# A change to a kernel

A Trainium2 kernel in Tile. Each change is traced through the code before it is run; then its result is given, and at the end why.

## The inputs

From the reference program:

~~~python
D_MODEL = 1024
BATCH = 1
SEQ = 1024
DEPTH = 1
N_ATT_HEADS = 8
ATT_HEAD_DIM = 64
ATT_WIDTH = N_ATT_HEADS * ATT_HEAD_DIM
KV_LATENT = 128
IDX_HEADS = 4
IDX_DIM = 64
TOPK_MAX = 256
Q_BLOCK = 128
N_MLP_GROUPS = 8
MLP_GROUP_DIM = 64
MLP_WIDTH = N_MLP_GROUPS * MLP_GROUP_DIM
CHUNK = 128
MIX_WIDTH = ATT_WIDTH + MLP_WIDTH
D_FF = 2816
DEEPNORM_ALPHA = float((2 * DEPTH) ** 0.25)
DEEPNORM_BETA = float((8 * DEPTH) ** -0.25)
LN_EPS = 1e-5
IN_COLS = ATT_WIDTH + KV_LATENT + IDX_HEADS * IDX_DIM + IDX_DIM + IDX_HEADS + 2 * MLP_WIDTH
SPLITS = tuple(np.cumsum([ATT_WIDTH, KV_LATENT, IDX_HEADS * IDX_DIM, IDX_DIM, IDX_HEADS]).tolist())
kernel_name = "hybrid_dsa_gmlp_macaron_deepnorm"
_first_inputs = setup_inputs
_narrow_inputs = setup_inputs
~~~

The reference program's inputs, by name, type and shape:

~~~text
x: float32 [1, 1024, 1024]
ffn1_w1: float32 [1, 1024, 2816]
ffn1_w3: float32 [1, 1024, 2816]
ffn1_w2: float32 [1, 2816, 1024]
ln1_g: float32 [1, 1024]
ln1_b: float32 [1, 1024]
w_in: float32 [1, 1024, 1988]
kv_norm_g: float32 [1, 128]
w_uk: float32 [1, 8, 128, 64]
w_uv: float32 [1, 8, 128, 64]
gmlp_ln_g: float32 [1, 512]
gmlp_ln_b: float32 [1, 512]
gmlp_ws: float32 [1, 8, 128, 128]
gmlp_bs: float32 [1, 8, 128]
w_out: float32 [1, 1024, 1024]
ln2_g: float32 [1, 1024]
ln2_b: float32 [1, 1024]
ffn2_w1: float32 [1, 1024, 2816]
ffn2_w3: float32 [1, 1024, 2816]
ffn2_w2: float32 [1, 2816, 1024]
ln3_g: float32 [1, 1024]
ln3_b: float32 [1, 1024]
~~~

## The kernel

This version passes the check below.

~~~python
from contextlib import ExitStack
import concourse.bass as bass
import concourse.tile as tile
from concourse import mybir
from concourse.masks import make_identity
F32 = mybir.dt.float32
F32R = mybir.dt.float32r
I32 = mybir.dt.int32
BF16 = mybir.dt.bfloat16
AF = mybir.ActivationFunctionType
ALU = mybir.AluOpType
AX = mybir.AxisListType
P = 128
T = 1024
D = 1024
KD = D // P
NT = T // P
HALF = 512
DFF = 2816
NF = DFF // P
NH = 8
EPS = 1e-5
BIG = float(2 ** 100)
ALPHA = float(2 ** 0.25)
N_PAGES = 21
N_W = 12
N_RAW = 3
class Net:
    def __init__(self, ctx, nc, tc, ins, out):
        self.nc, self.tc, self.ins, self.out = nc, tc, ins, out
        pool = lambda name, **kw: ctx.enter_context(tc.tile_pool(name=name, **kw))
        self.const = pool("const", bufs=1)
        self.big = pool("big", bufs=1)
        self.work = pool("work", bufs=1)
        self.psum = pool("psum", bufs=1, space=bass.MemoryType.PSUM)
        self.dram = pool("dram", bufs=1, space=bass.MemoryType.DRAM)
        self.n = 0
        self.ident = self.const.tile([P, P], F32, tag="ident", name="ident")
        make_identity(nc, self.ident)
        self.act_hi = self.big.tile([P, NT, KD, P], F32R, tag="ahi", name="act_hi")
        self.act_lo = self.big.tile([P, NT, KD, P], F32R, tag="alo", name="act_lo")
    def name(self, s):
        self.n += 1
        return f"{s}_{self.n}"
    def page(self, s, shape=(P, 1024), dt=F32):
        return self.work.tile(list(shape), dt, tag="page", bufs=N_PAGES, name=self.name(s))
    def wpage(self, s, shape=(P, 1024)):
        return self.work.tile(list(shape), F32R, tag="w", bufs=N_W, name=self.name(s))
    def raw(self, s, shape=(P, 1024)):
        return self.work.tile(list(shape), F32, tag="raw", bufs=N_RAW, name=self.name(s))
    def tmp(self, s, shape=(P, HALF), dt=F32):
        return self.work.tile(list(shape), dt, tag="tmp", bufs=5, name=self.name(s))
    def small(self, s, w):
        return self.work.tile([P, w], F32, tag=f"s{w}", bufs=16 if w == 1 else 6, name=self.name(s))
    def flags(self, n):
        return self.tmp("flags", (P, 1024), BF16)[:, :n]
    def bank(self, s):
        return self.psum.tile([P, HALF], F32, tag="one", bufs=4, name=self.name(s))
    def banks(self, s):
        return self.psum.tile([P, 2 * HALF], F32, tag="two", bufs=2, name=self.name(s))
    def split(self, src, hi, lo, eng=None):
        nc = self.nc
        nc.scalar.activation(hi, src, AF.Copy)
        (eng or nc.vector).tensor_tensor(lo, src, hi.bitcast(F32), ALU.subtract)
    def load_w(self, src, s, shape=(P, 1024), eng=None):
        raw = self.raw(s, shape)
        self.nc.sync.dma_start(raw, src)
        hi, lo = self.wpage(s + "h", shape), self.wpage(s + "l", shape)
        self.split(raw, hi, lo, eng)
        return hi, lo
    def mm3(self, out, a, b, start, stop):
        mm = self.nc.tensor.matmul
        mm(out, a[0], b[0], start=start, stop=False)
        mm(out, a[0], b[1], start=False, stop=False)
        mm(out, a[1], b[0], start=False, stop=stop)
    def act_cols(self, h, k):
        s = slice(4 * h, 4 * h + 4)
        return self.act_hi[:, s, k, :], self.act_lo[:, s, k, :]
    def act_tile(self, t, k):
        return self.act_hi[:, t, k, :], self.act_lo[:, t, k, :]
    def rsqrt(self, y, v, scale, eps):
        V = self.nc.vector
        w = v.shape[-1]
        h, t, i = (self.small("rs", w) for _ in range(3))
        V.tensor_scalar(t, v, float(scale), float(eps), ALU.mult, ALU.add)
        V.tensor_scalar(h, t, -0.5, None, ALU.mult)
        V.tensor_scalar(i.bitcast(I32), t.bitcast(I32), 1, None, ALU.logical_shift_right)
        V.tensor_scalar(y.bitcast(I32), i.bitcast(I32), -1, 0x5F3759DF, ALU.mult, ALU.add)
        for _ in range(3):
            V.tensor_tensor(t, y, y, ALU.mult)
            V.tensor_tensor(t, t, h, ALU.mult)
            V.scalar_tensor_tensor(y, t, 1.5, y, ALU.add, ALU.mult)
    def layernorm(self, dst, src, g, b, spread=False):
        nc, V = self.nc, self.nc.vector
        n = src.shape[-1]
        c = n // HALF
        st = self.small("st", 6 * c)
        for j in range(c):
            V.bn_stats(st[:, 6 * j : 6 * j + 6], src[:, j * HALF : (j + 1) * HALF])
        mv, rs = self.small("mv", 2), self.small("rstd", 1)
        V.bn_aggr(mv, st)
        self.rsqrt(rs, mv[:, 1:2], 1.0, EPS)
        if spread:
            nm = self.small("nm", 1)
            V.scalar_tensor_tensor(nm, mv[:, 0:1], -1.0, rs, ALU.mult, ALU.mult)
            for j in range(c):
                s = slice(j * HALF, (j + 1) * HALF)
                nc.scalar.activation(dst[:, s], src[:, s], AF.Identity, bias=nm, scale=rs)
                nc.gpsimd.tensor_tensor(dst[:, s], dst[:, s], g[:, s], ALU.mult)
                (V if spread == "add" else nc.gpsimd).tensor_tensor(dst[:, s], dst[:, s], b[:, s], ALU.add)
            return
        V.scalar_tensor_tensor(dst, src, mv[:, 0:1], g, ALU.subtract, ALU.mult)
        V.scalar_tensor_tensor(dst, dst, rs, b, ALU.mult, ALU.add)
    def rows(self, name):
        src = self.ins[name]
        n = src.shape[-1]
        t = self.page(name, (P, n))
        self.nc.sync.dma_start(t, src.partition_broadcast(P))
        return t
    def to_act(self, t, src):
        for q in range(2):
            ps = self.bank("tr")
            for j in range(4):
                k = 4 * q + j
                self.nc.tensor.transpose(ps[:, j * P : (j + 1) * P], src[:, k * P : (k + 1) * P], self.ident)
            ps = ps.rearrange("p (k c) -> p k c", k=4)
            self.split(ps, self.act_hi[:, t, 4 * q : 4 * q + 4, :], self.act_lo[:, t, 4 * q : 4 * q + 4, :])
    def ffn(self, w13, w2, begin, load_acc, norm, after):
        nc = self.nc
        G = 2
        NG = NF // G
        L = NG - 1
        W13, W2, H, acc = {}, {}, {}, []
        def load13(f, j):
            W13[f, j] = self.load_w(w13[f, :, j], "w13", (P, KD, P))
        def load2(g):
            for f in range(g * G, g * G + G):
                W2[f] = self.load_w(w2[f], "w2")
        def p1(f, h):
            ps = self.banks("ab")
            for j in range(2):
                o = ps[:, j * HALF : (j + 1) * HALF]
                for k in range(KD):
                    w = W13[f, j]
                    self.mm3(o, (w[0][:, k], w[1][:, k]), self.act_cols(h, k), k == 0, k == KD - 1)
            s = self.tmp("s")
            nc.scalar.activation(s, ps[:, :HALF], AF.Silu)
            nc.vector.tensor_tensor(s, s, ps[:, HALF:], ALU.mult)
            hh = self.page("h", (P, 2, HALF), F32R)
            self.split(s, hh[:, 0], hh[:, 1])
            H[f, h] = hh
        def p2(groups, t):
            h = t // 4
            fs = [f for g in groups for f in range(g * G, g * G + G)]
            tl = slice((t % 4) * P, (t % 4) * P + P)
            for mh in range(2):
                ms = slice(mh * HALF, (mh + 1) * HALF)
                ps = self.bank("y")
                for f in fs:
                    hh, w = H[f, h], W2[f]
                    self.mm3(ps, (hh[:, 0, tl], hh[:, 1, tl]), (w[0][:, ms], w[1][:, ms]), f == fs[0], f == fs[-1])
                nc.vector.scalar_tensor_tensor(acc[t][:, ms], ps, 0.5, acc[t][:, ms], ALU.mult, ALU.add)
        half = lambda h: range(4 * h, 4 * h + 4)
        load13(0, 0)
        begin(0)
        load13(0, 1)
        load13(1, 0)
        load13(1, 1)
        for g in range(L):
            f0 = g * G
            p1(f0, 0)
            if g == 0:
                begin(1)
            p1(f0 + 1, 0)
            if g == 0:
                acc.extend(load_acc())
            for t in half(1) if g else ():
                p2([g - 1], t)
            load2(g)
            p1(f0, 1)
            p1(f0 + 1, 1)
            for f in range(f0 + G, f0 + 2 * G):
                for j in range(2):
                    load13(f, j)
            for t in half(0) if g < L - 1 else ():
                p2([g], t)
        f0 = L * G
        p1(f0, 0)
        p1(f0, 1)
        load2(L)
        p1(f0 + 1, 0)
        for t in half(0):
            p2([L - 1, L], t)
            norm(t, acc[t])
        p1(f0 + 1, 1)
        for t in half(1):
            p2([L - 1, L], t)
            norm(t, acc[t])
            for u in {4: (0, 1), 5: (2,), 6: (3,)}.get(t, ()):
                after(u, acc[u])
        return [lambda t=t: after(t, acc[t]) for t in half(1)]
    def load_x(self, h):
        for k in range(KD):
            r = self.page("xT", (P, HALF))
            self.nc.sync.dma_start(r, self.ins["xT"][k * P : (k + 1) * P, h * HALF : (h + 1) * HALF])
            s = slice(4 * h, 4 * h + 4)
            self.split(r.rearrange("p (t c) -> p t c", t=4), self.act_hi[:, s, k, :], self.act_lo[:, s, k, :])
    def load_acc(self, src):
        acc = []
        for t in range(NT):
            a = self.page("xacc")
            self.nc.sync.dma_start(a, src[t * P : (t + 1) * P, :])
            self.nc.scalar.activation(a, a, AF.Copy, scale=ALPHA)
            acc.append(a)
        return acc
    def mixer_consts(self):
        nc, ins = self.nc, self.ins
        c = self.const
        self.kvg = c.tile([P, P], F32, tag="kvg", name="kvg")
        nc.sync.dma_start(self.kvg, ins["kv_norm_g"].partition_broadcast(P))
        self.bs = c.tile([P, NH], F32, tag="bs", name="bs")
        nc.sync.dma_start(self.bs, ins["bsT"])
        self.wi = c.tile([P, NT, 4], F32, tag="wi", name="wi")
    def gate_consts(self):
        nc, ins = self.nc, self.ins
        raw = self.raw("ws", (P, NH, P))
        nc.sync.dma_start(raw, ins["wsT"])
        nc.gpsimd.affine_select(
            out=raw, in_=raw, pattern=[[0, NH], [1, P]], compare_op=ALU.is_ge, fill=0.0, base=0, channel_multiplier=-1
        )
        self.ws = self.wpage("wsh", (P, NH, P)), self.wpage("wsl", (P, NH, P))
        self.split(raw, *self.ws)
        self.glg = self.page("glg", (P, 2, HALF))
        nc.sync.dma_start(self.glg[:, 0], ins["gmlp_ln_g"].partition_broadcast(P))
        nc.sync.dma_start(self.glg[:, 1], ins["gmlp_ln_b"].partition_broadcast(P))
    def w_uk(self):
        nc, ins = self.nc, self.ins
        raw = self.raw("wuk", (P, NH, P))
        nc.sync.dma_start(raw, ins["w_ukT"])
        nc.scalar.activation(raw, raw, AF.Copy, scale=0.125)
        self.wuk = self.wpage("wukh", (P, NH, P)), self.wpage("wukl", (P, NH, P))
        self.split(raw, *self.wuk)
    def w_uv(self):
        nc = self.nc
        raw = self.raw("wuv", (P, 4, 2, 64))
        nc.sync.dma_start(raw, self.ins["w_uvT"])
        hi, lo = self.wpage("wuvh", (P, 4, 2, P)), self.wpage("wuvl", (P, 4, 2, P))
        nc.gpsimd.memset(hi.bitcast(F32), 0.0)
        nc.gpsimd.memset(lo.bitcast(F32), 0.0)
        for j in range(2):
            s = slice(64 * j, 64 * j + 64)
            self.split(raw[:, :, j], hi[:, :, j, s], lo[:, :, j, s])
        self.wuv = hi, lo
    def load_t(self, i):
        return self.load_w(self.ins["w_inT"][i], "wT", (P, KD, P), self.nc.gpsimd)
    def proj_t(self, w, t0, n):
        ps = self.bank("pT")[:, : n * P]
        for k in range(KD):
            x = self.act_hi[:, t0 : t0 + n, k, :], self.act_lo[:, t0 : t0 + n, k, :]
            self.mm3(ps, (w[0][:, k], w[1][:, k]), x, k == 0, k == KD - 1)
        return ps
    def piece(self, src):
        w = src.shape[-1]
        ws = [self.load_w(src[j], "wN", (P, 2, w), self.nc.gpsimd) for j in range(4)]
        for t in range(NT):
            ps = self.bank("pN")[:, :w]
            for k in range(KD):
                u = ws[k // 2]
                self.mm3(ps, self.act_tile(t, k), (u[0][:, k % 2], u[1][:, k % 2]), k == 0, k == KD - 1)
            yield t, ps
    def stack(self, dst, ps, lo, s):
        nc = self.nc
        for j in range(2):
            r = slice(64 * j, 64 * j + 64)
            nc.scalar.activation(dst[j][r, s], ps[r], AF.Copy)
            nc.vector.tensor_tensor(lo[r, s], ps[r], dst[j][r, s].bitcast(F32), ALU.subtract)
        for j in range(2):
            nc.gpsimd.dma_start(dst[j][64 - 64 * j : 128 - 64 * j, s], lo[64 * j : 64 * j + 64, s])
    def mm2(self, out, a, b):
        self.nc.tensor.matmul(out, a, b[0], start=True, stop=False)
        self.nc.tensor.matmul(out, a, b[1], start=False, stop=True)
    def indexer_operands(self, tail):
        self.ki = self.page("kih", dt=F32R), self.page("kil", dt=F32R)
        self.qi = [self.page("qi", dt=F32R) for _ in range(4)]
        lo = [self.page("qil", dt=F32R) for _ in range(2)]
        ws = [self.load_t(i) for i in (6, 4, 5)]
        for h in range(2):
            for i, w in enumerate(ws):
                t0 = 4 if h else 2 if i else 0
                n = 4 * h + 4 - t0
                ps = self.proj_t(w, t0, n)
                s = slice(t0 * P, (t0 + n) * P)
                if i:
                    self.stack(self.qi[2 * i - 2 : 2 * i], ps, lo[i - 1], s)
                else:
                    self.split(ps, self.ki[0][:, s], self.ki[1][:, s])
            for f in tail if h == 0 else ():
                f()
    def latent(self, craw):
        nc, V = self.nc, self.nc.vector
        ms, rs = self.small("ms", NT), self.small("crs", NT)
        for t in range(NT):
            st, mv = self.small("st", 6), self.small("mv", 2)
            V.bn_stats(st, craw[:, t])
            V.bn_aggr(mv, st)
            V.scalar_tensor_tensor(ms[:, t : t + 1], mv[:, 0:1], mv[:, 0:1], mv[:, 1:2], ALU.mult, ALU.add)
        self.rsqrt(rs, ms, 1.0, EPS)
        for t in range(NT):
            V.scalar_tensor_tensor(craw[:, t], craw[:, t], rs[:, t : t + 1], self.kvg, ALU.mult, ALU.mult)
        self.c = self.page("ch", (P, NT, P), F32R), self.page("cl", (P, NT, P), F32R)
        self.split(craw, *self.c)
        self.cT = self.page("cTh", dt=F32R), self.page("cTl", dt=F32R)
        for q in range(2):
            ps = self.bank("tr")
            for j in range(4):
                nc.tensor.transpose(ps[:, j * P : (j + 1) * P], craw[:, 4 * q + j], self.ident)
            s = slice(q * HALF, (q + 1) * HALF)
            self.split(ps, self.cT[0][:, s], self.cT[1][:, s])
    @staticmethod
    def chunks(s):
        return (1, max(s, 256)) if s <= HALF else (2, s // 2)
    def scores(self, i):
        nc = self.nc
        s = (i + 1) * P
        n, w = self.chunks(s)
        dst = self.score[i]
        tl = slice(i * P, (i + 1) * P)
        for h in range(4):
            ps = self.banks("lg")
            for j in range(n):
                ks = slice(j * w, (j + 1) * w)
                self.mm2(ps[:, j * HALF : j * HALF + w], self.qi[h][:, tl], (self.ki[0][:, ks], self.ki[1][:, ks]))
            rl = self.page("relu")[:, :s]
            view = ps.rearrange("p (j c) -> p j c", j=2)[:, :n, :w]
            nc.scalar.activation(rl.rearrange("p (j c) -> p j c", j=n), view, AF.Relu)
            wi = self.wi[:, i, h : h + 1]
            if h == 0:
                nc.vector.tensor_scalar(dst, rl, wi, None, ALU.mult)
            else:
                nc.vector.scalar_tensor_tensor(dst, rl, wi, dst, ALU.mult, ALU.add)
        nc.gpsimd.affine_select(
            out=dst[:, i * P :], in_=dst[:, i * P :], pattern=[[-1, P]], compare_op=ALU.is_ge, fill=-3.0e38, base=0, channel_multiplier=1
        )
    def topk(self, blocks, n_act):
        nc, V = self.nc, self.nc.vector
        w = len(blocks)
        tag = f"tk{blocks[0]}"
        val, fa, fb, d, m, thr, fn, need = (self.const.tile([P, w], F32, tag=f"{tag}{n}", name=f"{tag}{n}") for n in range(8))
        di, mi, fni = d.bitcast(I32), m.bitcast(I32), fn.bitcast(I32)
        for j, i in enumerate(blocks):
            nc.gpsimd.memset(thr[:, j : j + 1], float((i + 1) * P - (512 if j < n_act else 256)))
        def below(f, j):
            s = self.score[blocks[j]]
            V.tensor_scalar(self.flags(s.shape[-1]), s, f, None, ALU.is_lt, ALU.add, accum_out=val[:, j : j + 1])
        def count(f):
            for j, i in enumerate(blocks):
                fj = 0.0 if f is None else f[:, j : j + 1]
                if j < n_act:
                    s = self.score[i]
                    out = self.flags(s.shape[-1])
                    nc.scalar.activation(out, s, AF.Sign, bias=fj, scale=-1.0, accum_out=val[:, j : j + 1])
                else:
                    below(fj, j)
            V.tensor_tensor(di, val, thr, ALU.is_gt)
        count(None)
        V.tensor_scalar(mi, di, -1.0, None, ALU.mult)
        V.tensor_scalar(fa.bitcast(I32), mi, 1 << 30, None, ALU.bitwise_xor)
        yield
        for b in range(30, -1, -1):
            V.tensor_scalar(fni, fa.bitcast(I32), (1 << b) >> 1, None, ALU.bitwise_xor)
            count(fa)
            V.scalar_tensor_tensor(fb.bitcast(I32), di, b, fni, ALU.logical_shift_left, ALU.bitwise_xor)
            fa, fb = fb, fa
            yield
        if n_act:
            c = slice(0, n_act)
            fi = fa.bitcast(I32)[:, c]
            V.tensor_scalar(mi[:, c], mi[:, c], 1, None, ALU.bitwise_or)
            V.tensor_tensor(fni[:, c], fi, mi[:, c], ALU.add)
            for j in range(n_act):
                below(fn[:, j : j + 1], j)
            V.tensor_scalar(val[:, c], val[:, c], -256.0, None, ALU.add)
            V.tensor_tensor(di[:, c], val[:, c], thr[:, c], ALU.is_le)
            V.tensor_scalar(di[:, c], di[:, c], -1.0, None, ALU.mult)
            V.tensor_tensor(di[:, c], di[:, c], mi[:, c], ALU.bitwise_and)
            V.tensor_tensor(fi, fi, di[:, c], ALU.add)
            yield
        if 3 in blocks:
            b1, b2 = (self.page("bias", (P, 2048), BF16) for _ in range(2))
            self.bias.update({3: b1[:, :512], 4: b1[:, 512:1152], 5: b1[:, 1152:1920], 6: b2[:, :896], 7: b2[:, 896:1920]})
        for j, i in enumerate(blocks):
            s = self.score[i]
            n = s.shape[-1]
            t = fa[:, j : j + 1]
            V.tensor_scalar(self.flags(n), s, t, 256.0, ALU.is_gt, ALU.subtract, accum_out=need[:, j : j + 1])
            eq = self.flags(n)
            rank = self.page("rank")[:, :n]
            V.tensor_scalar(eq, s, t, None, ALU.is_equal)
            V.tensor_tensor_scan(rank, eq, eq, 0.0, ALU.add, ALU.max)
            V.scalar_tensor_tensor(eq, rank, need[:, j : j + 1], eq, ALU.is_gt, ALU.mult)
            V.scalar_tensor_tensor(eq, s, t, eq, ALU.is_lt, ALU.add)
            V.tensor_scalar(self.bias[i], eq, -BIG, None, ALU.mult)
            yield
    def pump(self, n):
        for _ in range(n):
            for g in list(self.bg):
                try:
                    next(g)
                except StopIteration:
                    self.bg.remove(g)
    def gate_norm(self, h):
        nc = self.nc
        vn = [[self.page("vn", (P, 4, 256), F32R) for _ in range(2)] for _ in range(2)]
        for t in range(4 * h, 4 * h + 4):
            v = self.v[t // 2][:, t % 2]
            self.layernorm(v, v, self.glg[:, 0], self.glg[:, 1], True)
            for q in range(2):
                self.split(v[:, q * 256 : q * 256 + 256], vn[q][0][:, t % 4], vn[q][1][:, t % 4], nc.gpsimd)
        return vn
    def gate(self, vn):
        nc = self.nc
        for q in range(2):
            sv = self.page("sv", (P, 4, 256))
            for gg in range(4):
                g = 4 * q + gg
                ps = self.bank("sv")[:, :256]
                s = slice(gg * 64, gg * 64 + 64)
                self.mm3(ps, (self.ws[0][:, g], self.ws[1][:, g]), (vn[q][0][:, :, s], vn[q][1][:, :, s]), True, True)
                nc.scalar.activation(
                    sv[:, :, s], ps.rearrange("p (c d) -> p c d", c=4), AF.Identity, bias=self.bs[:, g : g + 1]
                )
            self.sv.append(sv)
    def gated(self, t, ps, u0):
        nc = self.nc
        V = nc.gpsimd
        u = self.tmp("u", (P, 384))
        nc.scalar.activation(u, ps, AF.Gelu_apprx_tanh)
        s0, s1 = self.sv[2 * (t // 4)][:, t % 4], self.sv[2 * (t // 4) + 1][:, t % 4]
        gm = self.tmp("gm")
        V.tensor_tensor(gm[:, 0:128], u0[:, t], s0[:, 0:128], ALU.mult)
        V.tensor_tensor(gm[:, 128:256], u[:, 0:128], s0[:, 128:256], ALU.mult)
        V.tensor_tensor(gm[:, 256:512], u[:, 128:384], s1, ALU.mult)
        return gm
    def to_gmT(self, t, gm):
        nc = self.nc
        if t % 2 == 0:
            self.gmT.append((self.page("gmh", (P, 2, 4, P), F32R), self.page("gml", (P, 2, 4, P), F32R)))
        hi, lo = self.gmT[-1]
        pt = self.bank("tr")
        for j in range(4):
            nc.tensor.transpose(pt[:, j * P : (j + 1) * P], gm[:, j * P : (j + 1) * P], self.ident)
        self.split(pt.rearrange("p (j c) -> p j c", j=4), hi[:, t % 2], lo[:, t % 2])
    def load_wout(self, part):
        return [self.load_w(self.ins["w_out"][part * 4 + k], "wo", eng=self.nc.gpsimd) for k in range(4)]
    def wout(self, wo, lhs, x, scale):
        for mh in range(2):
            ms = slice(mh * HALF, (mh + 1) * HALF)
            ps = self.bank("y")
            for k in range(4):
                self.mm3(ps, lhs(k), (wo[k][0][:, ms], wo[k][1][:, ms]), k == 0, k == 3)
            self.nc.vector.scalar_tensor_tensor(x[:, ms], x[:, ms], scale, ps, ALU.mult, ALU.add)
    def q_abs(self, between):
        q = []
        for j in range(4):
            w = self.load_t(j)
            two = [self.page("q", dt=F32R) for _ in range(2)]
            lo = self.page("ql", dt=F32R)
            for h in range(2):
                self.stack(two, self.proj_t(w, 4 * h, 4), lo, slice(h * HALF, (h + 1) * HALF))
            q.extend(two)
            between()
        self.w_uk()
        for h in range(2):
            for head in range(NH):
                ps = self.bank("qa")
                u = [x[:, head] for x in self.wuk]
                qh = q[head][:, h * HALF : (h + 1) * HALF]
                self.nc.tensor.matmul(ps, u[0], qh, start=True, stop=False)
                self.nc.tensor.matmul(ps, u[1], qh, start=False, stop=True)
                s = slice(4 * h, 4 * h + 4)
                self.split(ps.rearrange("p (t c) -> p t c", t=4), self.act_hi[:, s, head, :], self.act_lo[:, s, head, :])
    def softmax(self, i, head):
        nc, V = self.nc, self.nc.vector
        s = (i + 1) * P
        n, w = self.chunks(s)
        ps = self.banks("sc")
        for j in range(n):
            ks = slice(j * w, (j + 1) * w)
            self.mm3(ps[:, j * HALF : j * HALF + w], self.act_tile(i, head), (self.cT[0][:, ks], self.cT[1][:, ks]), True, True)
        if head % 4 < 2:
            p = self.page("p")
        else:
            p = self.work.tile([P, 1024], F32, tag="w", bufs=N_W, name=self.name("p"))
        m, l = self.small("m", 1), self.small("l", 1)
        view = ps.rearrange("p (j c) -> p j c", j=2)[:, :n, :w]
        pv = p[:, : n * w].rearrange("p (j c) -> p j c", j=n)
        bv = self.bias[i].rearrange("p (j c) -> p j c", j=n)
        V.tensor_tensor_reduce(pv, view, bv, 1.0, -3.0e38, ALU.add, ALU.max, m)
        V.tensor_scalar(m, m, -1.0, None, ALU.mult)
        p = p[:, :s]
        nc.scalar.activation(p, p, AF.Exp, bias=m, accum_out=l)
        V.reciprocal(l, l)
        nc.gpsimd.tensor_scalar(p, p, l, 0.0, ALU.mult, ALU.add)
        return p
    def attend(self, i, hg, ps4, olat):
        nc = self.nc
        o = self.bank("ol")
        for j in range(i + 1):
            pt = self.bank("tr")
            for hh in range(4):
                nc.tensor.transpose(pt[:, hh * P : (hh + 1) * P], ps4[hh][:, j * P : (j + 1) * P], self.ident)
            pT = self.page("pT", (P, 2, HALF), F32R)
            self.split(pt, pT[:, 0], pT[:, 1])
            self.mm3(o, (self.c[0][:, j], self.c[1][:, j]), (pT[:, 0], pT[:, 1]), j == 0, j == i)
        o = o.rearrange("p (h c) -> p h c", h=4)
        self.split(o, olat[0][:, :, i % 2], olat[1][:, :, i % 2])
    def attention(self, wo, x1, norm, after):
        nc = self.nc
        ready, olat, attT, later = {}, {}, {}, []
        def values(job):
            pair, hg, b = job
            if b == 0:
                olat[pair, hg] = [self.page("ol", (P, 4, 2, P), F32R) for _ in range(2)]
            self.attend(2 * pair + b, hg, ready.pop(job), olat[pair, hg])
        def heads(pair, hg):
            if hg == 0:
                attT[pair] = [self.page("at", (P, 4, 2, P), F32R) for _ in range(2)]
            at = attT[pair]
            for jj in range(2):
                ps = self.bank("at")[:, :256]
                for e in range(2):
                    w = [x[:, 2 * hg + jj, e] for x in self.wuv]
                    o = [x[:, 2 * jj + e] for x in olat[pair, hg]]
                    self.mm3(ps, w, o, e == 0, e == 1)
                ps = ps.rearrange("p (b c) -> p b c", b=2)
                self.split(ps, at[0][:, 2 * hg + jj], at[1][:, 2 * hg + jj])
        def outputs(pair):
            for b in range(2):
                t = 2 * pair + b
                x = self.raw("xr")
                nc.sync.dma_start(x, x1[t * P : (t + 1) * P, :])
                at = attT[pair]
                self.wout(wo, lambda k: (at[0][:, k, b], at[1][:, k, b]), x, 1.0)
                norm(t, x)
                later.append([2, lambda t=t, x=x: after(t, x)])
        prev = None
        for job in [(pair, hg, b) for pair in range(4) for hg in range(2) for b in range(2)]:
            pair, hg, b = job
            ready[job] = [self.softmax(2 * pair + b, 4 * hg + hh) for hh in range(4)]
            for l in later:
                l[0] -= 1
            while later and later[0][0] <= 0:
                later.pop(0)[1]()
            if prev:
                values(prev)
                if prev[2]:
                    heads(*prev[:2])
                if prev[1:] == (1, 1):
                    outputs(prev[0])
            prev = job
        values(prev)
        heads(*prev[:2])
        outputs(prev[0])
        return [f for _, f in later]
    def mixer(self, x1, tail, norm, after):
        nc, ins = self.nc, self.ins
        self.mixer_consts()
        self.indexer_operands(tail)
        self.v = [self.page("v", (P, 2, HALF)) for _ in range(4)]
        craw = self.page("c", (P, NT, P))
        for t, ps in self.piece(ins["w_inA"]):
            nc.scalar.activation(craw[:, t], ps[:, 0:128], AF.Copy)
            nc.scalar.activation(self.wi[:, t], ps[:, 128:132], AF.Copy, scale=0.0625)
            nc.scalar.activation(self.v[t // 2][:, t % 2, 0:252], ps[:, 132:384], AF.Gelu_apprx_tanh)
        pg = [self.page("score") for _ in range(5)]
        self.score = {7: pg[0], 6: pg[1][:, :896], 5: pg[2][:, :768], 4: pg[3][:, :640], 2: pg[3][:, 640:], 3: pg[4][:, :512]}
        b0 = self.const.tile([P, 896], BF16, tag="bias", name="bias")
        self.bias = {0: b0[:, :256], 1: b0[:, 256:512], 2: b0[:, 512:]}
        for i in range(2):
            nc.gpsimd.memset(self.bias[i], 0.0)
            nc.gpsimd.affine_select(
                out=self.bias[i], in_=self.bias[i], pattern=[[-1, 256]], compare_op=ALU.is_ge, fill=-BIG, base=i * P, channel_multiplier=1
            )
        for i in (2, 3, 4, 5, 6, 7):
            self.scores(i)
        self.bg = [self.topk([2, 3], 1), self.topk([6, 5, 7, 4], 2)]
        u0 = self.page("u0", (P, NT, P))
        self.gate_consts()
        self.sv, self.gmT = [], []
        for t, ps in self.piece(ins["w_inB"]):
            nc.scalar.activation(self.v[t // 2][:, t % 2, 252:512], ps[:, 0:260], AF.Gelu_apprx_tanh)
            nc.scalar.activation(u0[:, t], ps[:, 260:388], AF.Gelu_apprx_tanh)
            if t == 3:
                vn = self.gate_norm(0)
            self.pump(1)
        self.gate(vn)
        gm = []
        for t, ps in self.piece(ins["w_inC"]):
            if t == 0:
                vn = self.gate_norm(1)
            gm.append(self.gated(t, ps, u0))
            if t:
                self.to_gmT(t - 1, gm[t - 1])
            if t == 3:
                self.gate(vn)
            self.pump(2)
        self.to_gmT(7, gm[7])
        wo = self.load_wout(1)
        for t in range(NT):
            x = self.page("xr")
            nc.sync.dma_start(x, x1[t * P : (t + 1) * P, :])
            hi, lo = self.gmT[t // 2]
            self.wout(wo, lambda k: (hi[:, t % 2, k], lo[:, t % 2, k]), x, ALPHA)
            nc.sync.dma_start(x1[t * P : (t + 1) * P, :], x)
            self.pump(2)
        self.q_abs(lambda: self.pump(2))
        self.pump(1000)
        self.latent(craw)
        self.w_uv()
        wo = self.load_wout(0)
        return self.attention(wo, x1, norm, after)
    def run(self):
        nc, ins = self.nc, self.ins
        x1 = self.dram.tile([T, D], F32, tag="x1", name="x1_spill")
        x2 = self.dram.tile([T, D], F32, tag="x2", name="x2_spill")
        gb = {}
        def normed(n, dst, spread):
            def norm(t, x):
                if n not in gb:
                    gb[n] = self.rows(f"ln{n}_g"), self.rows(f"ln{n}_b")
                self.layernorm(x, x, *gb[n], spread if n < 3 or t < 7 else False)
                nc.sync.dma_start(dst[t * P : (t + 1) * P, :], x)
            return norm
        tail = self.ffn(ins["ffn1_w13"], ins["ffn1_w2"], self.load_x, lambda: self.load_acc(ins["x"]), normed(1, x1, "add"), self.to_act)
        tail = self.mixer(x1, tail, normed(2, x2, True), self.to_act)
        def begin(h):
            for f in tail if h else ():
                f()
        self.ffn(ins["ffn2_w13"], ins["ffn2_w2"], begin, lambda: self.load_acc(x2), normed(3, self.out[0], "add"), lambda t, x: None)
def layouts(i):
    import numpy as np
    c = np.ascontiguousarray
    a = {}
    x = i["x"][0]
    a["x"], a["xT"] = c(x), c(x.T)
    for f in ("ffn1", "ffn2"):
        w = np.stack([i[f + "_w1"][0], i[f + "_w3"][0]])
        a[f + "_w13"] = c(w.reshape(2, KD, P, NF, P).transpose(3, 2, 0, 1, 4))
        a[f + "_w2"] = c(i[f + "_w2"][0].reshape(NF, P, D))
    for n in ("ln1", "ln2", "ln3"):
        a[n + "_g"], a[n + "_b"] = c(i[n + "_g"][0]), c(i[n + "_b"][0])
    w = i["w_in"][0]
    cols = lambda lo, n: w[:, lo : lo + n]
    q, lat, qi, ki, wi, u, v = (cols(o, n) for o, n in ((0, 512), (512, 128), (640, 256), (896, 64), (960, 4), (964, 512), (1476, 512)))
    wt = np.concatenate([q, qi, ki, ki], 1)
    a["w_inT"] = c(wt.reshape(KD, P, 7, P).transpose(2, 1, 0, 3))
    for n, p in (("A", [lat, wi, v[:, :252]]), ("B", [v[:, 252:], u[:, :128]]), ("C", [u[:, 128:]])):
        a["w_in" + n] = c(np.concatenate(p, 1).reshape(4, 2, P, -1).transpose(0, 2, 1, 3))
    a["kv_norm_g"] = c(i["kv_norm_g"][0])
    a["gmlp_ln_g"], a["gmlp_ln_b"] = c(i["gmlp_ln_g"][0]), c(i["gmlp_ln_b"][0])
    a["bsT"] = c(i["gmlp_bs"][0].T)
    a["wsT"] = c(i["gmlp_ws"][0].transpose(2, 0, 1))
    uk = i["w_uk"][0].transpose(2, 0, 1)
    a["w_ukT"] = c(np.concatenate([uk, uk], 0))
    a["w_uvT"] = c(i["w_uv"][0].transpose(1, 0, 2).reshape(P, 4, 2, 64))
    a["w_out"] = c(i["w_out"][0].reshape(KD, P, D))
    return a
def program(nc, shapes):
    ins = {n: nc.dram_tensor(f"in_{n}_dram", s, F32, kind="ExternalInput").ap() for n, s in shapes.items()}
    out = nc.dram_tensor("out_0_dram", (1, T, D), F32, kind="ExternalOutput").ap()
    with tile.TileContext(nc) as tc, ExitStack() as ctx:
        Net(ctx, nc, tc, ins, out).run()
def kernel(**inputs):
    import numpy as np
    import concourse.bacc as bacc
    from concourse.bass_utils import run_bass_kernel_spmd
    arrays = layouts({n: np.asarray(v) for n, v in inputs.items()})
    nc = bacc.Bacc("TRN2", target_bir_lowering=False, num_devices=1, dynamic_dma_scratch_size=1024)
    program(nc, {n: v.shape for n, v in arrays.items()})
    r = run_bass_kernel_spmd(nc, [{f"in_{n}_dram": v for n, v in arrays.items()}], core_ids=[0])
    return r.results[0]["out_0_dram"]
~~~

## The check

Each version is built for the chip and then run in the instruction-level simulator with its race detector on. The run must end, and the outputs must be finite and agree with the reference within bounds. A version can fail by a data race, a semaphore race, a deadlock, NaN or inf, wrong values, a read of memory that it has not written, or a refusal by the build. The simulator fills memory that was never written with NaN and refuses most reads of bytes that still belong to an earlier tile. Tile gives a tile its slot at its first write; tiles of one tag take their slots in the order in which the code first writes them, while other ready work may be reordered; a deadlock over slots is found when the kernel is built.

## Change 1, to the kernel above

~~~diff
--- before.py
+++ after.py
@@ -675,7 +675,7 @@
     import concourse.bacc as bacc
     from concourse.bass_utils import run_bass_kernel_spmd
     arrays = layouts({n: np.asarray(v) for n, v in inputs.items()})
-    nc = bacc.Bacc("TRN2", target_bir_lowering=False, num_devices=1, dynamic_dma_scratch_size=1024)
+    nc = bacc.Bacc("TRN2", target_bir_lowering=False, num_devices=1, dynamic_dma_scratch_size=2048)
     program(nc, {n: v.shape for n, v in arrays.items()})
     r = run_bass_kernel_spmd(nc, [{f"in_{n}_dram": v for n, v in arrays.items()}], core_ids=[0])
     return r.results[0]["out_0_dram"]
~~~

### Trace

1. The diff has one hunk. In `bacc.Bacc(...)`, `dynamic_dma_scratch_size` goes from 1024 to 2048. It touches the DMA-descriptor scratch in SBUF, and through it the bytes left for the pools. No tile, tag, bank, semaphore, index or instruction changes.

2. What does the number measure? The Trainium skill's SBUF page gives 224 KiB active per partition on trn2, with the SWDGE descriptor ring carved out of it, 16 KiB per partition normally. The kernel overrides that size. Read as bytes per partition, the scratch grows by 1024 bytes in each partition. Active space is 224 * 1024 = 229376 bytes.

3. Does a larger ring harm the DMAs? Only `stack` issues from GpSimd: `nc.gpsimd.dma_start(dst[j][64 - 64 * j : 128 - 64 * j, s], lo[64 * j : 64 * j + 64, s])`. It moves 64 partitions of at most 512 fp32. More ring room takes nothing from it, and its operands are unchanged. The remaining question is space, which must be added up in bytes.

4. Pool `big`: `act_hi` and `act_lo` are [P, 8, 8, 128] at 4 bytes, 32768 each. Sum 65536.

5. Pool `work`, large tags:
   - `page`: the largest shape is 4096 bytes ((P, 1024) F32, (P, 2, 512) F32R, (P, 2048) BF16, (P, 4, 256)). 21 * 4096 = 86016.
   - `w`: largest 4096; the `wN` pieces are at most 2 * 388 * 4 = 3104. 12 * 4096 = 49152.
   - `raw`: 3 * 4096 = 12288.
   - `tmp`: 512 F32 or 1024 BF16, 2048 bytes. 5 * 2048 = 10240.
   Sum 157696.

6. Pool `work`, small tags, with tiles rounded to 32 bytes per partition as Tile pads SBUF:
   - `s1`: 16 * 32 = 512.
   - `s2` (`mv`): 6 * 32 = 192.
   - `s6` (`st` for 512 columns and in `latent`): 24 bytes to 32, 6 * 32 = 192.
   - `s12` (`st` for 1024 columns): 48 bytes to 64, 6 * 64 = 384.
   - `s8` (`ms`, `crs` and the `rs` temporaries of width 8): 6 * 32 = 192.
   Sum 1472, so `work` is 159168.

7. Pool `const`: `ident` 512, `kvg` 512, `bs` 8 * 4 = 32, `wi` 8 * 4 * 4 = 128, `bias` 896 * 2 = 1792. `topk` makes 8 tags `tk2*` of [P, 2] and 8 tags `tk6*` of [P, 4], 8 and 16 bytes each, padded to 32: 16 * 32 = 512. Sum 3488.

8. Total of the pools: 65536 + 159168 + 3488 = 228192. Before the change, 228192 + 1024 = 229216, which leaves 160 bytes of 229376. That agrees with the earlier version building. After it, 228192 + 2048 = 230240, over the limit by 864 bytes.

9. Does the finding depend on the padding? Without rounding, the small tags are 64 + 48 + 144 + 288 + 192 = 736 and the `topk` tags 64 + 128 = 192. The pools then total 65536 + 157696 + 736 + 3168 = 227136, and with 2048 they reach 229184, which would leave 192 bytes. So the result turns on the 32-byte rounding, which the rule for SBUF tiles states. Any constants that the builder itself keeps in SBUF are not in the printed lines and could only add to the total.

10. Could pools share bytes over time? All SBUF pools are entered on the one `ExitStack` in `program` through `ctx.enter_context` and stay open until `run()` has finished. None is released early, so all three stand side by side with the scratch. `psum` holds 4 * 2048 + 2 * 4096 = 16384 bytes, exactly its 8 banks, in a separate memory; `dram` is separate too.

11. Order, semaphores and values: every instruction and dependency is as before, so no race, NaN or stale read has a source in this hunk. The one fault is the space sum, and it is met at allocation, before anything runs. The forecast is that the build refuses the kernel for lack of SBUF, some 864 bytes per partition short. What remains uncertain is the padding and the unit of the scratch size.

Verdict before the run: the build refuses it (chance of passing: 8 in 100).

### Result

The version was refused by the build.

~~~text
ValueError: Not enough space for pool "work" with 155.4375 kb per partition, max_allocated=0 in MemoryType.SB. There was 154.4375 kb per partition left
  Pool allocated at kernel.py:31
  line 679, in kernel: program(nc, {n: v.shape for n, v in arrays.items()})
  line 671, in program: with tile.TileContext(nc) as tc, ExitStack() as ctx:
~~~

## Trying a fix

Step 8 found this fault. Its `work` sum, 159168 bytes, is the message's 155.4375 kb; 154.4375 kb was left, so the shortage is 1024 bytes, 160 above its 864. Dropping one 2048-byte `tmp` slot covers it and keeps the 2048 scratch.

~~~diff
--- before.py
+++ after.py
@@ -50,5 +50,5 @@
         return self.work.tile(list(shape), F32, tag="raw", bufs=N_RAW, name=self.name(s))
     def tmp(self, s, shape=(P, HALF), dt=F32):
-        return self.work.tile(list(shape), dt, tag="tmp", bufs=5, name=self.name(s))
+        return self.work.tile(list(shape), dt, tag="tmp", bufs=4, name=self.name(s))
     def small(self, s, w):
         return self.work.tile([P, w], F32, tag=f"s{w}", bufs=16 if w == 1 else 6, name=self.name(s))
~~~

`work` falls to 157120 bytes, 153.4375 kb, leaving 1024 bytes of the 154.4375 kb. The risk is slot pressure on `tmp`. In code order at most three such tiles live together: `gm[t - 1]`, `u` and `gm` in `gated`. `ffn` holds one `s`. Four slots therefore suffice without a deadlock. Values are unchanged; only waits and scheduling can move, so a pass is very likely. Chance of passing: 94 in 100.

The patched version passed the check.

The run confirms that `bufs=4` brings `work` within the space left and that four `tmp` slots cause no deadlock; the patched version was not run on a chip. The patch cures the fault and keeps the 2048 scratch. It gives up one slot of possible overlap among the users of `tmp`. Lowering `N_RAW` by one would free 4096 bytes, more than is needed, and no run tested it.

## Why change 1 failed

The rule that decides the case is the message's own: a pool must fit in what is left of the partition, here once the other open pools, the scratch and the 160 bytes that no printed line allocates are taken out. The 224 KiB limit and the DMA-descriptor scratch come from the Trainium skill's SBUF page. Before the change only an exact fit protected these lines: with the smaller scratch, the space left equalled the size of `work`, with nothing to spare.

On a chip. The build refuses this version, so no program exists and nothing reaches a chip.

The trace in hindsight. Steps 5, 6 and 8 decided it: their sum for `work` equals the message's figure to the byte.

Step 8 is false in two figures. It says the earlier version "leaves 160 bytes"; the message implies 0. It says "over the limit by 864 bytes"; the shortage is 1024. Both miss the same 160 bytes, which no printed line allocates and which step 9 had allowed for as constants the builder might keep. Step 11 repeats "some 864 bytes per partition short".

The result settles the two doubts left open in step 11: tiles are rounded to 32 bytes per partition, and the scratch size counts bytes per partition. Without rounding, `work` would be 157696 + 736 = 158432 bytes, which does not match the message. The patched version agrees with this accounting.

To carry over. When a change enlarges `dynamic_dma_scratch_size` or an SBUF pool, add up all open SBUF pools in bytes per partition with each tile rounded to 32 bytes, and compare the free space with the growth. Where the passing version fits by a few hundred bytes or less, allow for small allocations that the kernel does not print.
